# A change to a kernel

A Trainium2 kernel in raw Bass. Each change is traced through the code before it is run; then its result is given, and at the end why.

## The inputs

From the reference program:

~~~python
D_MODEL = 1024
BATCH = 1
SEQ = 256
DEPTH = 1
MIX_WIDTH = D_MODEL
HEAD_DIM = 64
ATTN_WIDTH = MIX_WIDTH // 2
N_ATTN_HEADS = ATTN_WIDTH // HEAD_DIM
CONV_WIDTH = MIX_WIDTH - ATTN_WIDTH
CONV_GROUPS = 8
CONV_KERNEL = 31
MOBA_BLOCK = 256
MOBA_TOPK = 3
Q_CHUNK = 32
N_BUCKETS = 32
MAX_DISTANCE = 1024
FFN_HIDDEN = 2816
FFN_CONV = 3
EPS = 1e-6
NEG = -1e30
kernel_name = "hymba_moba_conformer_convffn_adaln"
_drawn_inputs = setup_inputs
def setup_inputs(seed: int = 0) -> dict:
    key = jax.random.key(seed)
    ks = jax.random.split(key, 20)
    D, F = D_MODEL, FFN_HIDDEN
    n_in = 3 * ATTN_WIDTH + 2 * CONV_WIDTH
    nrm = jax.random.normal
    f32 = jnp.float32
    return {
        "x": nrm(ks[0], (BATCH, SEQ, D), f32),
        "c": nrm(ks[1], (BATCH, D), f32),
        "rel_bias": 0.5 * nrm(ks[2], (N_ATTN_HEADS, N_BUCKETS), f32),
        "ada_w": 0.5 * D ** -0.5 * nrm(ks[3], (DEPTH, D, 6 * D), f32),
        "ada_b": 0.02 * nrm(ks[4], (DEPTH, 6 * D), f32),
        "norm1_g": 1.0 + 0.05 * nrm(ks[5], (DEPTH, D), f32),
        "w_in": D ** -0.5 * nrm(ks[6], (DEPTH, D, n_in), f32),
        "q_norm_g": 1.0 + 0.05 * nrm(ks[7], (DEPTH, HEAD_DIM), f32),
        "k_norm_g": 1.0 + 0.05 * nrm(ks[8], (DEPTH, HEAD_DIM), f32),
        "conv_dw_w": CONV_KERNEL ** -0.5 * nrm(ks[9], (DEPTH, CONV_KERNEL, CONV_WIDTH), f32),
        "conv_dw_b": 0.02 * nrm(ks[10], (DEPTH, CONV_WIDTH), f32),
        "conv_norm_g": 1.0 + 0.05 * nrm(ks[11], (DEPTH, CONV_WIDTH), f32),
        "conv_norm_b": 0.02 * nrm(ks[12], (DEPTH, CONV_WIDTH), f32),
        "w_out": MIX_WIDTH ** -0.5 * nrm(ks[13], (DEPTH, MIX_WIDTH, D), f32),
        "norm2_g": 1.0 + 0.05 * nrm(ks[14], (DEPTH, D), f32),
        "w_up": D ** -0.5 * nrm(ks[15], (DEPTH, D, 2 * F), f32),
        "ffn_dw_w": FFN_CONV ** -0.5 * nrm(ks[16], (DEPTH, FFN_CONV, 2 * F), f32),
        "ffn_dw_b": 0.02 * nrm(ks[17], (DEPTH, 2 * F), f32),
        "w_down": F ** -0.5 * nrm(ks[18], (DEPTH, F, D), f32),
    }
def setup_inputs(seed=0):
    import zlib
    import numpy as np
    out = dict(_drawn_inputs(seed))
    spreads = {}
    factors = {'rel_bias': 2.933,
     'ada_b': 2.775,
     'norm1_g': 6.585,
     'q_norm_g': 8.0,
     'k_norm_g': 8.0,
     'conv_dw_b': 8.0,
     'conv_norm_g': 7.189,
     'conv_norm_b': 29.733,
     'norm2_g': 3.757,
     'ffn_dw_b': 8.0}
    for name, (base, spread) in spreads.items():
        noise = np.random.default_rng([zlib.crc32(name.encode()), seed]).standard_normal(out[name].shape)
        drawn = base * np.exp(spread * noise) if base else spread * noise
        out[name] = __import__('jax').numpy.asarray(drawn.astype(out[name].dtype))
    for name, factor in factors.items():
        out[name] = (out[name] * factor).astype(out[name].dtype)
    return out
~~~

## The kernel

This version passes the check below. Parts that the changes do not touch are left out, as marked.

~~~python
import math
from contextlib import ExitStack
import numpy as np
import concourse.bass as bass
from concourse import mybir
D_MODEL, SEQ = 1024, 256
HEADS, HEAD_DIM = 8, 64
CONV_TAPS, FFN_TAPS = 31, 3
FFN_HIDDEN = 2816
N_BUCKETS, MAX_DISTANCE = 32, 1024
EPS, NEG = 1e-6, -1e30
P = 128
KT = D_MODEL // P
ST = SEQ // P
CT = D_MODEL // 2 // P
FT = FFN_HIDDEN // P
SLOT = 2048
# ... lines 18 to 20 left out
    if _i + 1 < FT // 2:
        UP_DOWN += [("up", 2 * _i + 2), ("up", 2 * _i + 3)]
    UP_DOWN += [("down", _i)]
ADA_AFTER = {("conv", 2): 1, ("conv", 3): 1, ("qk", 0): 1, ("qk", 1): 1, ("qk", 2): 1, ("qk", 3): 2}
# ... lines 25 to 31 stand in the diff
    if _s not in STREAM:
        STREAM.append(_s)
    for _ in range(ADA_AFTER.get(_s, 0)):
        STREAM.append(("ada", _ada))
        _ada += 1
ADA_LATE = range(_ada, 3 * KT)
# ... lines 38 to 48 stand in the diff
for _name, _n in [("c", KT), ("norm1_g", KT), ("norm2_g", KT), ("sh1_b", KT), ("sc1_b", KT), ("sh2_b", KT),
                  ("sc2_b", KT), ("conv_w", CT * CONV_TAPS), ("conv_b", CT), ("gn_g", CT), ("gn_b", CT),
                  ("ffn_w", 2 * FT * FFN_TAPS), ("ffn_b", 2 * FT), ("q_g", 1), ("k_g", 1)]:
    COLS[_name] = (_at, _n)
    _at += _n
N_COLS = _at
TAPS = [(t, i) for p in (0, 2) for i in range(CONV_TAPS) for t in (p, p + 1)]
# ... lines 56 to 65 left out
def hymba_layer(nc, stream, x_t, x_rows, cols_in, ada_b_gates, rel_bias, out):
    f32, f32r = mybir.dt.float32, mybir.dt.float32r
    ALU, ACT = mybir.AluOpType, mybir.ActivationFunctionType
    toeplitz_rows = nc.dram_tensor("toeplitz_rows", [HEADS, 384], f32, kind="Internal").ap()
    ctx = ExitStack()
    with ctx:
        def sb(name, shape, dt=f32):
            return ctx.enter_context(nc.sbuf_tensor(name, shape, dt))
        def sem(name):
            return ctx.enter_context(nc.semaphore(name))
        bank = [ctx.enter_context(nc.psum_tensor(f"bank{i}", [P, 512], f32)) for i in range(8)]
        raw = sb("raw", [P, RAW, SLOT])
        w_hi = sb("w_hi", [P, PARTS, SLOT], f32r)
        w_lo = sb("w_lo", [P, PARTS, SLOT], f32r)
        xt = sb("xt", [P, KT, SEQ])
        xmod = sb("xmod", [P, KT, SEQ])
        act_hi = sb("act_hi", [P, KT, SEQ], f32r)
        act_lo = sb("act_lo", [P, KT, SEQ], f32r)
# ... lines 84 to 93 left out
        ident = sb("ident", [P, P])
        ones = sb("ones", [P, P])
# ... lines 96 to 100 left out
        bias_rows = sb("bias_rows", [HEADS, 384])
        bias = sb("bias", [P, HEADS, SEQ])
        glu_gate = sb("glu_gate", [P, 2, SEQ])
        glu = sb("glu", [P, CT, SEQ + CONV_TAPS - 1])
        conv = sb("conv", [P, CT, SEQ])
# ... lines 106 to 128 left out
        att_rows = glu_gate[:, :, 0:P]
# ... lines 130 to 132 left out
        out_rows = xmod[:, :, :].rearrange("p (i a) b -> p i (a b)", i=2 * ST)
        hid_hi = sb("hid_hi", [P, 4, SEQ], f32r)
        hid_lo = sb("hid_lo", [P, 4, SEQ], f32r)
        eps = sb("eps", [P, 1])
        spare = sb("spare", [P, 2])
        raw_ready = [sem(f"raw_ready{i}") for i in range(RAW)]
        cols_ready, xt_left, xt_right, xr_ready = (sem(s) for s in ("cols_ready", "xt_left", "xt_right", "xr_ready"))
        gates_b_ready, table_ready = sem("gates_b_ready"), sem("table_ready")
        rows_filled, rows_stored, bias_ready = sem("rows_filled"), sem("rows_stored"), sem("bias_ready")
        norm1_copied, norm1_turned, norm1_read, norm1_scale = (
            sem(s) for s in ("norm1_copied", "norm1_turned", "norm1_read", "norm1_scale"))
        qk_rs_hi, gn_rs_hi, groups_ready = sem("qk_rs_hi"), sem("gn_rs_hi"), sem("groups_ready")
        pool_step, ones_ready, consts_ready = sem("pool_step"), sem("ones_ready"), sem("consts_ready")
        ada_used, w_used = sem("ada_used"), sem("w_used")
# ... lines 147 to 154 stand in the diff
        xn_full, xn_hi, xn_lo, xn_lo_pool = (sem(s) for s in ("xn_full", "xn_hi", "xn_lo", "xn_lo_pool"))
        sig_ready, glu_ready = sem("sig_ready"), sem("glu_ready")
        tap = sem("tap")
        qk_raw, qk_sq_ready, qk_ssq, qk_std, qk_inverted, qk_turned, qk_rs, qk_bc, qk_normed = (
            sem(s) for s in ("qk_raw", "qk_sq_ready", "qk_ssq", "qk_std", "qk_inverted", "qk_turned", "qk_rs", "qk_bc", "qk_normed"))
        v_ready, rinv_ready, xhat_ready, mixed = sem("v_ready"), sem("rinv_ready"), sem("xhat_ready"), sem("mixed")
        scores, biased, peaked, exped, inverted, turned, turned_copied, attended, att_scaled, att_turned, att_hi, att_lo = (
            sem(s) for s in ("scores", "biased", "peaked", "exped", "inverted", "turned", "turned_copied", "attended",
                             "att_scaled", "att_turned", "att_hi", "att_lo"))
        gn_mean, gn_centred, gn_sq, gn_ssq, gn_std, gn_inverted, gn_turned, gn_rs, gn_bc, gn_scaled, gn_silu, mix_hi, mix_lo = (
            sem(s) for s in ("gn_mean", "gn_centred", "gn_sq", "gn_ssq", "gn_std", "gn_inverted", "gn_turned", "gn_rs", "gn_bc", "gn_scaled",
                             "gn_silu", "mix_hi", "mix_lo"))
        x2_part, x2_left, x2_right, x2_sq, x2_sq_last, x2_half, x2_std, x2_rs, x2_diag, x2_turned, xn2_full, xn2_hi, xn2_lo, xn2_lo_pool = (
            sem(s) for s in ("x2_part", "x2_left", "x2_right", "x2_sq", "x2_sq_last", "x2_half", "x2_std", "x2_rs", "x2_diag", "x2_turned",
                             "xn2_full", "xn2_hi", "xn2_lo", "xn2_lo_pool"))
        tap2, tap1, tap0, gated, hidden, hid_hi_ready, hid_lo_ready, down_done = (
            sem(s) for s in ("tap2", "tap1", "tap0", "gated", "hidden", "hid_hi_ready", "hid_lo_ready", "down_done"))
        out_part, out_ready, out_left, stored = sem("out_part"), sem("out_ready"), sem("out_left"), sem("stored")
        def col(name, i=0):
            a, _ = COLS[name]
# ... lines 175 to 178 left out
        def slot(kind, i):
            return raw[:, AT[kind, i] % RAW, :]
        def arrived(eng, kind, i):
            n = AT[kind, i]
            eng.wait_ge(raw_ready[n % RAW], 16 * (n // RAW + 1))
        def parts(m):
# ... lines 185 to 191 stand in the diff
        HIGH_AT_HEAD = {0: SP_AT["out", 0], 1: SP_AT["out", 1], 4: SP_AT["out", 2], 7: SP_AT["out", 3]}
        LOW_AT_HEAD = {2: SP_AT["out", 0], 3: SP_AT["out", 1], 5: SP_AT["out", 2]}
        block = ctx.enter_context(nc.Block())
        @block.sync
        def _(sp):
            sp.dma_start(xt[:, 0:KT // 2, :], x_t[:, 0:KT // 2, :]).then_inc(xt_left, 16)
            sp.dma_start(xt[:, KT // 2:, :], x_t[:, KT // 2:, :]).then_inc(xt_right, 16)
            sp.dma_start(cols[:, :], cols_in).then_inc(cols_ready, 16)
            for n, (kind, i) in enumerate(STREAM):
                if n >= RAW:
                    k0, i0 = STREAM[n - RAW]
                    if k0 == "ada":
                        sp.wait_ge(ada_used, i0 + 1)
                    else:
                        sp.wait_ge(lo_done, SP_AT[k0, i0] + 1)
                        if SP_AT[k0, i0] in POOL_LOW:
                            sp.wait_ge(lo_rest, POOL_LOW.index(SP_AT[k0, i0]) + 1)
                sp.dma_start(raw[:, n % RAW, :], stream[n]).then_inc(raw_ready[n % RAW], 16)
                if (kind, i) == ("v", 1):
                    sp.wait_ge(rows_stored, 16)
                    sp.dma_start(bias[:, :, :], bass.AP(toeplitz_rows.tensor, 0, [[1, P], [384, HEADS], [1, SEQ]])
# ... lines 213 to 224 left out
        def _(pool):
# ... lines 226 to 230 left out
            chained(nc.gpsimd.memset(eps[:, :], EPS))
            nc.gpsimd.memset(ones[:, :], 1.0).then_inc(ones_ready, 1)
            pool.dma_start(table[:, :], rel_bias).then_inc(table_ready, 16)
            chained(nc.gpsimd.memset(half_mean[:, :], 0.0))
            chained(nc.gpsimd.memset(glu[:, :, 0:CONV_TAPS - 1], 0.0))
            chained(nc.gpsimd.memset(groups[:, :, :], 0.0))
            chained(nc.gpsimd.memset(to_group[:, :, :], 0.0))
            chained(nc.gpsimd.memset(ident[:, :], 0.0))
# ... lines 239 to 246 left out
            chained(nc.gpsimd.affine_select(out=ident[:, :], in_=ident[:, :], compare_op=ALU.not_equal, fill=1.0,
# ... lines 248 to 251 left out
            buckets = bucket_ranges()
            pool.wait_ge(table_ready, 16)
            nc.gpsimd.memset(bias_rows[:, 0:P - 1], NEG).then_inc(rows_filled, 1)
            nc.gpsimd.memset(bias_rows[:, 383:384], NEG).then_inc(rows_filled, 1)
            def fill_rows(some):
                for b, lo, hi in some:
# ... lines 258 to 284 stand in the diff
                    gn_square(1)
                low_rest(m)
            pool.wait_ge(xr_ready, 16)
            for t in range(ST):
                pool.wait_ge(x2_part, 2 * t + 1)
                nc.gpsimd.tensor_tensor(xr[:, t, 0:512], xr[:, t, 0:512], tmp[:, 2 * t, :], ALU.add).then_inc(x2_left, 1)
            for k in range(1, KT, 2):
                pool.wait_ge(xn2_hi, k + 1)
                nc.gpsimd.tensor_tensor(act_lo[:, k, :], xt[:, k, :], act_hi[:, k, :].bitcast(f32),
                                        ALU.subtract).then_inc(xn2_lo_pool, 1)
# ... lines 295 to 298 left out
        def _(act):
            def split_hi(m):
                if m >= len(SPLIT):
                    return
                arrived(act, *SPLIT[m])
                if m >= PARTS:
                    act.wait_ge(w_used, m - PARTS + 1)
                nc.scalar.activation(w_hi[:, m % PARTS, :], slot(*SPLIT[m]), ACT.Copy).then_inc(hi_done, 1)
            act.wait_ge(ones_ready, 1)
# ... lines 308 to 313 stand in the diff
            act.wait_ge(consts_ready, 1)
            nc.scalar.activation(from_group[:, :, :], groups, ACT.Copy).then_inc(groups_ready, 1)
            def copy_rows(k):
                act.wait_ge(ada_used, k + 1)
                if k >= 2:
                    act.wait_ge(norm1_turned, k - 1)
                nc.scalar.activation(mod_rows[:, (k % 2) * 2 * P:(k % 2 + 1) * 2 * P], bank[2 + k % 2][:, 0:2 * P],
                                     ACT.Copy).then_inc(norm1_copied, 1)
            act.wait_ge(ssq_ready, 1)
            nc.scalar.activation(rms[:, :], bank[7][:, 0:SEQ], ACT.Sqrt, scale=1.0 / D_MODEL,
                                 bias=eps[:, :]).then_inc(rms_ready, 1)
            def xn_high(k):
                act.wait_ge(xhat_ready, k + 1)
# ... lines 327 to 351 stand in the diff
                if j >= 2:
                    act.wait_ge(qk_ssq, j - 1)
                nc.scalar.activation(qk_sq[:, j % 2, :], bank[j % 2][:, :], ACT.Square).then_inc(qk_sq_ready, 1)
            def after(m):
                kind, i = SPLIT[m]
                if kind == "conv":
                    conv_gate(i)
                elif kind == "qk":
                    qk_raw_out(i)
                    if i == CT - 1:
                        act.wait_ge(qk_ssq, CT)
                        nc.scalar.activation(qk_stat[:, :], bank[6][:, 0:ST * 16], ACT.Sqrt, scale=1.0 / HEAD_DIM,
                                             bias=eps[:, :]).then_inc(qk_std, 1)
            for m in range(SP_AT["v", 1] + 1):
                if m >= 1:
                    after(m - 1)
                if 1 <= m <= SP_AT["v", 1] - 2:
                    split_hi(m + 2)
            def exps(h):
                for t, (a, b, _) in enumerate(ROWS):
# ... lines 372 to 375 left out
            def turn_copy(h):
# ... lines 377 to 379 left out
                nc.scalar.activation(prob_t[:, h % 2, :], bank[2][:, 0:384], ACT.Copy).then_inc(turned_copied, 1)
            def att_hi_part(j):
                act.wait_ge(att_turned, j + 1)
                nc.scalar.activation(act_hi[:, j, :], bank[5][:, SEQ:], ACT.Copy).then_inc(att_hi, 1)
            def gn_deviation():
                act.wait_ge(gn_ssq, 1)
                nc.scalar.activation(gn_stat[:, :], bank[6][:, 0:ST * 8], ACT.Sqrt, scale=1.0 / 64,
                                     bias=eps[:, :]).then_inc(gn_std, 1)
            def gate_out(n):
                act.wait_ge(gate_bc, n + 1)
                nc.scalar.activation(gate[:, 0, n * 512:n * 512 + 512], bank[4][:, :], ACT.Copy).then_inc(gate_ready, 1)
            def mod_rows_out():
                act.wait_ge(ada_used, 3 * KT)
                nc.scalar.activation(mod_rows[:, :], bank[7][:, :], ACT.Copy).then_inc(mod_rows_ready, 1)
            def gn_swish():
                for j in range(CT):
                    act.wait_ge(gn_scaled, j + 1)
                    nc.scalar.activation(xmod[:, CT + j, :], conv[:, j, :], ACT.Silu, bias=col("gn_b", j)).then_inc(gn_silu, 1)
            nc.scalar.activation(half2[:, 0:1], eps[:, :], ACT.Exp)
            act.wait_ge(w_used, SP_AT["v", 1] + 1)
            for t in range(ST):
                nc.scalar.activation(v[:, t, :], bank[4 + t][:, :], ACT.Copy).then_inc(v_ready, 1)
# ... lines 402 to 423 left out
            for i in range(2 * ST):
# ... lines 425 to 435 left out
                if i % 2 == 0:
                    act.wait_ge(x2_sq, i + 1)
                    nc.scalar.activation(half2[:, t:t + 1], ssq2[:, i:i + 1], ACT.Identity, scale=1.0 / D_MODEL,
                                         bias=eps[:, :]).then_inc(x2_half, 1)
# ... lines 440 to 444 left out
            for n in range(2):
                act.wait_ge(gate_bc, n + 3)
                nc.scalar.activation(gate[:, 1, n * 512:n * 512 + 512], bank[4 + n][:, :], ACT.Copy).then_inc(gate2_ready, 1)
# ... lines 448 to 452 left out
            def tap_two(t):
                act.wait_ge(w_used, SP_AT["up", t] + 1)
# ... lines 455 to 463 left out
            def hid_high(t):
                act.wait_ge(hidden, t + 1)
                if t >= 4:
                    act.wait_ge(w_used, SP_AT["down", t // 2 - 2] + 1)
                nc.scalar.activation(hid_hi[:, t % 4, :], hid[:, t % 2, :], ACT.Copy).then_inc(hid_hi_ready, 1)
            m0 = SP_AT["up", 0]
            for m in range(m0, len(SPLIT)):
                done = m > m0 and SPLIT[m - 1][0] == "up"
                if done:
                    tap_two(SPLIT[m - 1][1])
                if m > m0:
                    split_hi(m + 2)
                if done:
                    gate_silu(SPLIT[m - 1][1])
                    hid_high(SPLIT[m - 1][1])
# ... lines 479 to 481 left out
        def _(dve):
            def split_lo(m):
                if m >= len(SPLIT):
                    return
                dve.wait_ge(hi_done, m + 1)
                arrived(dve, *SPLIT[m])
                if m >= PARTS:
                    dve.wait_ge(w_used, m - PARTS + 1)
                cut = slice(0, POOL_FROM if m in POOL_LOW else SLOT)
# ... lines 491 to 510 stand in the diff
                dve.wait_ge(xn_hi, k + 1)
                nc.vector.tensor_tensor(act_lo[:, k, :], xmod[:, k, :], act_hi[:, k, :].bitcast(f32),
                                        ALU.subtract).then_inc(xn_lo, 1)
            def norm1_columns(k):
# ... lines 515 to 520 left out
                nc.vector.scalar_tensor_tensor(scale[:, 0, k:k + 1], scale[:, 0, k:k + 1], 1.0, col("norm1_g", k), ALU.add,
                                               ALU.mult).then_inc(norm1_scale, 1)
                dve.wait_ge(norm1_scale, k + 1)
            def norm2_columns():
                dve.wait_ge(mod_cols_ready, 1)
                turned_rows = bank[0][:, :].rearrange("p (j q r) -> p q j r", j=4, q=4)
                nc.vector.tensor_tensor(shift[:, 1, :].rearrange("p (q j) -> p q j", q=2), turned_rows[:, 0:2, :, 0],
                                        cols_of("sh2_b").rearrange("p (q j) -> p q j", q=2), ALU.add)
                nc.vector.tensor_tensor(scale[:, 1, :].rearrange("p (q j) -> p q j", q=2), turned_rows[:, 2:4, :, 0],
                                        cols_of("sc2_b").rearrange("p (q j) -> p q j", q=2), ALU.add).then_inc(mod_cols_read, 1)
                dve.wait_ge(mod_cols_read, 1)
# ... lines 532 to 551 stand in the diff
                    j, i = TAPS[n_tap]
                    if glus[0] <= j:
                        return
                    w = col("conv_w", j * CONV_TAPS + i)
                    if i == 0:
                        dve.wait_ge(glu_ready, j + 1)
                        nc.vector.tensor_scalar(conv_sum(j), glu[:, j, 0:SEQ], w, col("conv_b", j), ALU.mult,
                                                ALU.add).then_inc(tap, 1)
                    else:
                        dve.wait_ge(tap, TAPS.index((j, i - 1)) + 1)
                        to = conv_sum(j) if i < CONV_TAPS - 1 else conv[:, j, :]
                        nc.vector.scalar_tensor_tensor(to, glu[:, j, i:i + SEQ], w, conv_sum(j),
                                                       ALU.mult, ALU.add).then_inc(tap, 1)
                    done_taps[0] = n_tap + 1
            def after(m):
# ... lines 567 to 573 stand in the diff
            for m in range(SP_AT["v", 0] + 1):
                if m >= 1:
                    after(m - 1)
                if 1 <= m <= SP_AT["v", 1] - 2:
                    split_lo(m + 2)
                if 2 <= m < SP_AT["v", 0]:
                    taps(14)
            def gn_centre(g):
                dve.wait_ge(gn_mean, g + 1)
                dve.wait_ge(tap, PAIR_TAPS[g])
                both = conv[:, 2 * g:2 * g + 2, :].rearrange("p a b -> p (a b)")
                nc.vector.tensor_tensor(both, both, bank[GN_BANK[g]][:, :], ALU.subtract).then_inc(gn_centred, 1)
            def gn_scale():
                dve.wait_ge(gn_sq, 2)
                for j in range(CT):
                    dve.wait_ge(gn_bc, j // 2 + 1)
                    half = slice((j % 2) * SEQ, (j % 2) * SEQ + SEQ)
                    nc.vector.scalar_tensor_tensor(conv[:, j, :], conv[:, j, :], col("gn_g", j),
                                                   bank[GN_BANK[j // 2]][:, half], ALU.mult, ALU.mult).then_inc(gn_scaled, 1)
            def mix_parts():
                for j in range(CT):
                    dve.wait_ge(gn_silu, j + 1)
                    nc.vector.tensor_copy(act_hi[:, CT + j, :], xmod[:, CT + j, :]).then_inc(mix_hi, 1)
                for j in range(CT):
                    dve.wait_ge(mix_hi, j + 1)
                    nc.vector.tensor_tensor(act_lo[:, CT + j, :], xmod[:, CT + j, :], act_hi[:, CT + j, :].bitcast(f32),
                                            ALU.subtract).then_inc(mix_lo, 1)
            def qk_normalise(j):
                dve.wait_ge(qk_bc, j + 1)
                dve.wait_ge(qk_raw, j + 1)
                for part, gain in enumerate((q_gain[:, :], col("k_g"))):
                    cut = slice(part * SEQ, (part + 1) * SEQ)
                    nc.vector.scalar_tensor_tensor(qk[:, j, cut], qk[:, j, cut], gain, bank[j % 2][:, cut], ALU.mult,
                                                   ALU.mult).then_inc(qk_normed, 1)
# ... lines 608 to 613 left out
            nc.vector.tensor_tensor(rstd_lo[:, :], bank[6][0:16, SEQ:2 * SEQ], rstd_hi[:, :].bitcast(f32),
                                    ALU.subtract).then_inc(qk_rs, 1)
# ... lines 616 to 625 left out
            def add_bias(h):
# ... lines 627 to 634 left out
                nc.vector.tensor_scalar(npeak[:, 2 * h:2 * h + 2], peak[:, 2 * h:2 * h + 2], -1.0, None,
                                        ALU.mult).then_inc(peaked, 1)
# ... lines 637 to 648 left out
            def att_lo_part(j):
                dve.wait_ge(att_hi, j + 1)
                nc.vector.tensor_tensor(act_lo[:, j, :], bank[5][:, SEQ:], act_hi[:, j, :].bitcast(f32),
                                        ALU.subtract).then_inc(att_lo, 1)
# ... lines 653 to 655 left out
            for h in range(HEADS):
# ... lines 657 to 669 left out
                elif h == 4:
# ... lines 671 to 675 left out
                    nc.vector.tensor_tensor(rstd_lo[0:8, :], bank[6][0:8, SEQ:2 * SEQ], rstd_hi[0:8, :].bitcast(f32),
                                            ALU.subtract).then_inc(gn_rs, 1)
# ... lines 678 to 689 left out
            def x2_diagonal(t):
# ... lines 691 to 693 left out
                nc.vector.tensor_scalar(diag[:, t, :], ident[:, :], rinv2[:, t:t + 1], None, ALU.mult).then_inc(x2_diag, 1)
            def gated_mixer(i):
                half = slice((i % 2) * 512, (i % 2) * 512 + 512)
                dve.wait_ge(mixed, i + 1)
                nc.vector.tensor_tensor(tmp[:, i, :], bank[OUT_BANK[i]][:, :], gate[:, 0, half], ALU.mult).then_inc(x2_part, 1)
# ... lines 699 to 706 left out
            nc.vector.tensor_tensor_reduce(out_rows[:, 2 * ST - 1, :], xr[:, ST - 1, 512:], xr[:, ST - 1, 512:], 1.0, 0.0,
                                           ALU.mult, ALU.add, ssq2[:, 2 * ST - 1:]).then_inc(x2_sq_last, 1)
            x2_diagonal(1)
            m, cut = SP_AT["up", 1], slice(0, SHARED_K * 2 * P)
            dve.wait_ge(hi_done, m + 1)
            arrived(dve, "up", 1)
            dve.wait_ge(w_used, m - PARTS + 1)
            nc.vector.tensor_tensor(w_lo[:, m % PARTS, cut], slot("up", 1)[:, cut], w_hi[:, m % PARTS, cut].bitcast(f32),
                                    ALU.subtract).then_inc(lo_shared, 1)
            for k in range(KT):
                dve.wait_ge(xn2_full, k + 1)
                nc.vector.tensor_copy(act_hi[:, k, :], xt[:, k, :]).then_inc(xn2_hi, 1)
                if k % 2 == 1:
                    dve.wait_ge(xn2_hi, k)
                    nc.vector.tensor_tensor(act_lo[:, k - 1, :], xt[:, k - 1, :], act_hi[:, k - 1, :].bitcast(f32),
                                            ALU.subtract).then_inc(xn2_lo, 1)
            cut = slice(SHARED_K * 2 * P, SLOT)
            nc.vector.tensor_tensor(w_lo[:, m % PARTS, cut], slot("up", 1)[:, cut], w_hi[:, m % PARTS, cut].bitcast(f32),
                                    ALU.subtract).then_inc(lo_done, 1)
            def earlier_taps(t):
                for g in range(2):
                    dve.wait_ge(tap2, 2 * t + g + 1)
                    nc.vector.scalar_tensor_tensor(ug[:, t % 2, g, 1:], bank[4 + 2 * (t % 2) + g][:, 0:SEQ - 1],
                                                   col("ffn_w", (g * FT + t) * FFN_TAPS + 1), ug[:, t % 2, g, 1:],
                                                   ALU.mult, ALU.add).then_inc(tap1, 1)
                for g in range(2):
                    dve.wait_ge(tap1, 2 * t + g + 1)
                    nc.vector.scalar_tensor_tensor(ug[:, t % 2, g, 2:], bank[4 + 2 * (t % 2) + g][:, 0:SEQ - 2],
                                                   col("ffn_w", (g * FT + t) * FFN_TAPS), ug[:, t % 2, g, 2:],
                                                   ALU.mult, ALU.add).then_inc(tap0, 1)
            def gate_hidden(t):
# ... lines 738 to 740 left out
                nc.vector.tensor_tensor(hid[:, t % 2, :], ug[:, t % 2, 0, :], silu_g[:, t % 2, :],
                                        ALU.mult).then_inc(hidden, 1)
            def hid_low(t):
                dve.wait_ge(hid_hi_ready, t + 1)
                if t >= 4:
                    dve.wait_ge(w_used, SP_AT["down", t // 2 - 2] + 1)
                nc.vector.tensor_tensor(hid_lo[:, t % 4, :], hid[:, t % 2, :], hid_hi[:, t % 4, :].bitcast(f32),
                                        ALU.subtract).then_inc(hid_lo_ready, 1)
# ... lines 749 to 758 left out
            for i in range(2 * ST - 1):
# ... lines 760 to 763 left out
                nc.vector.tensor_tensor(tmp[:, i % 2, :], bank[i][:, :], gate[:, 1, half], ALU.mult).then_inc(out_part, 1)
# ... lines 765 to 768 left out
            for a in (0, 256):
                nc.vector.tensor_tensor(tmp[:, 1, a:a + 256], bank[2 * ST - 1][:, a:a + 256], gate[:, 1, 512 + a:768 + a],
                                        ALU.mult).then_inc(out_part, 1)
# ... lines 772 to 775 left out
        def _(pe):
# ... lines 777 to 784 left out
            def acts(k, a, n):
                return act_hi[:, k, a:a + n], act_lo[:, k, a:a + n]
            def ready(m):
                pe.wait_ge(lo_done, m + 1)
                pe.wait_ge(hi_done, m + 1)
                if m in POOL_LOW:
                    pe.wait_ge(lo_rest, POOL_LOW.index(m) + 1)
            def ada(n, to):
                arrived(pe, "ada", n)
# ... lines 794 to 796 left out
                for q in range(4):
                    last = nc.tensor.matmul(bank[to][32 * q:32 * q + 32, :], silu_c[:, k:k + 1].to_broadcast([P, 32]),
                                            slot("ada", n)[:, 512 * q:512 * q + 512], start=(k == 0), stop=(k == KT - 1))
                last.then_inc(ada_used, 1)
            def turn_mod_rows(to):
                for j in range(4):
                    last = nc.tensor.transpose(bank[to][:, j * P:(j + 1) * P], mod_rows[:, j * P:(j + 1) * P], ident[:, :])
# ... lines 804 to 815 stand in the diff
                arrived(pe, "ada", k)
                if k >= 2:
                    pe.wait_ge(norm1_copied, k - 1)
                for i in range(2):
                    for q in range(4):
                        kk = 2 * q + i
                        last = nc.tensor.matmul(bank[2 + k % 2][32 * q:32 * q + 32, 0:2 * P],
                                                silu_c[:, kk:kk + 1].to_broadcast([P, 32]),
                                                slot("ada", k)[:, 2 * P * kk:2 * P * (kk + 1)], start=(i == 0), stop=(i == 1))
                last.then_inc(ada_used, 1)
            def ada_columns(k):
                pe.wait_ge(norm1_copied, k + 1)
                if k == 1:
                    pe.wait_ge(rms_ready, 1)
                if k >= 2:
                    pe.wait_ge(norm1_read, k - 1)
                for g in range(2):
                    a = (2 * (k % 2) + g) * P
                    last = nc.tensor.matmul(bank[6 + k % 2][:, 2 * k + g:2 * k + g + 1], mod_rows[:, a:a + P], pick[:, :],
                                            start=True, stop=True)
# ... lines 836 to 851 stand in the diff
                    if k == KT - 1:
                        last.then_inc(w_used, 1)
# ... lines 854 to 880 stand in the diff
                    for k in range(KT):
                        last = product(bank[to][:, c * SEQ:(c + 1) * SEQ], weights(m, k * 2 * P + c * P, P),
                                       acts(k, 0, SEQ), k == 0, k == KT - 1)
                last.then_inc(w_used, 1)
            ada_at = [KT]
            def later_ada(after):
                for _ in range(ADA_AFTER.get(after, 0)):
                    ada(ada_at[0], 2)
                    ada_at[0] += 1
# ... lines 890 to 897 stand in the diff
                for t in range(ST):
                    for part in range(2):
                        a = t * 16 + part * 8 + 2 * j
                        last = nc.tensor.matmul(bank[6][:, a:a + 2],
# ... lines 902 to 904 left out
            def qk_turn():
                pe.wait_ge(qk_inverted, 1)
                for t in range(ST):
                    last = nc.tensor.transpose(bank[6][0:16, SEQ + t * P:SEQ + (t + 1) * P],
                                               qk_inv[:, t * 16:(t + 1) * 16], ident[:, :])
                last.then_inc(qk_turned, 1)
            for j in range(CT):
# ... lines 912 to 918 stand in the diff
                if j >= 1:
                    qk_squares(j - 1)
                later_ada(("qk", j))
            def qk_spread(j):
# ... lines 923 to 926 left out
                else:
                    pe.wait_ge(qk_sq_ready, CT)
# ... lines 929 to 933 left out
            def gn_means(g):
                pe.wait_ge(tap, PAIR_TAPS[g])
                for c in range(2):
                    last = nc.tensor.matmul(bank[GN_BANK[g]][:, c * SEQ:(c + 1) * SEQ], half_mean[:, :],
                                            conv[:, 2 * g + c, :], start=True, stop=True)
                last.then_inc(gn_mean, 1)
            def gn_squares():
                for c in range(CT):
                    pe.wait_ge(gn_sq, c // 2 + 1)
                    for t in range(ST):
                        a = t * 8 + 2 * c
                        last = nc.tensor.matmul(bank[6][:, a:a + 2], xmod[:, c, t * P:(t + 1) * P],
                                                to_group[:, 0, 0:2], start=True, stop=True)
                last.then_inc(gn_ssq, 1)
            def gn_turn():
                pe.wait_ge(gn_inverted, 1)
                for t in range(ST):
                    last = nc.tensor.transpose(bank[6][0:8, SEQ + t * P:SEQ + (t + 1) * P], gn_inv[:, t * 8:(t + 1) * 8],
                                               ident[:, :])
# ... lines 953 to 975 left out
            v_half(0, 1).then_inc(w_used, 1)
# ... lines 977 to 984 left out
            v_half(1, 1).then_inc(w_used, 1)
            def head_scores(h):
                j, r = h // 2, slice(64 * (h % 2), 64 * (h % 2) + 64)
                pe.wait_ge(qk_normed, max(2 * (j + 1), 2 * CT if h < 2 else 0))
# ... lines 989 to 1022 left out
            def out_part(i, banks=range(2 * ST)):
                m, k = SP_AT["out", i // 2], OUT_TILES[i]
                ready(m)
                if k >= CT:
                    pe.wait_ge(mix_lo, k - CT + 1)
# ... lines 1028 to 1039 left out
            for h in range(HEADS):
# ... lines 1041 to 1064 left out
                elif h == 6:
                    pe.wait_ge(gn_scaled, CT)
                    out_part(0, [1, 2])
                    out_part(1, [1, 2]).then_inc(w_used, 1)
# ... lines 1069 to 1071 left out
            out_part(3).then_inc(w_used, 1)
# ... lines 1073 to 1076 left out
            out_part(5).then_inc(w_used, 1)
# ... lines 1078 to 1081 left out
            nc.tensor.transpose(bank[2][:, 0:P], ident[:, :], ident[:, :]).then_inc(w_used, 1)
            pe.wait_ge(att_lo, CT)
# ... lines 1084 to 1096 left out
            def up_pair():
                ready(SP_AT["up", 0])
                pe.wait_ge(hi_done, SP_AT["up", 1] + 1)
# ... lines 1100 to 1114 left out
                last.then_inc(w_used, 1)
# ... lines 1116 to 1118 left out
                last.then_inc(w_used, 1)
            def up(t):
# ... lines 1121 to 1127 left out
                last.then_inc(w_used, 1)
            def down(i):
# ... lines 1130 to 1143 left out
                if i < FT // 2 - 1:
                    last.then_inc(w_used, 1)
# ... lines 1146 to 1148 left out
def _layout(x, c, rel_bias, ada_w, ada_b, norm1_g, w_in, q_norm_g, k_norm_g, conv_dw_w, conv_dw_b, conv_norm_g,
# ... lines 1150 to 1157 left out
    ada = a["ada_w"][0].reshape(KT, P, 12, 512)
# ... lines 1159 to 1215 left out
~~~

## The check

Each version is built for the chip and then run in the instruction-level simulator with its race detector on. The run must end, and the outputs must be finite and agree with the reference within bounds. A version can fail by a data race, a semaphore race, a deadlock, NaN or inf, wrong values, a read of memory that it has not written, or a refusal by the build. The simulator fills memory that was never written with NaN and refuses most reads of bytes that still belong to an earlier tile.

## Change 1, to the kernel above

~~~diff
--- before.py
+++ after.py
@@ -25,7 +25,7 @@
 ADA_AT_HEAD = (1, 2, 1)
 SHARED_K = 3
 FIRST = 2
-STREAM = [("ada", 0), ("conv", 0), ("ada", 1), ("ada", 2), ("conv", 1),
+STREAM = [("ada", 0), ("conv", 0), ("ada", 1), ("conv", 1), ("ada", 2),
           ("ada", 3), ("ada", 4), ("ada", 5), ("ada", 6), ("ada", 7), ("conv", 2)]
 _ada = KT
 for _s in [("conv", j) for j in range(FIRST, CT)] + [("qk", j) for j in range(CT)] + [("v", 0), ("v", 1)]:
@@ -38,11 +38,13 @@
 STREAM += [("ada", n) for n in ADA_LATE] + [("out", j) for j in range(4)] + UP_DOWN
 OUT_TILES = [0, 1, 2, 4, 5, 6, 7, 3]
 SPLIT = [x for x in STREAM if x[0] != "ada"]
-POOL_LOW = range(3, 13)
+POOL_LOW = range(1, 13)
 AT = {x: n for n, x in enumerate(STREAM)}
 SP_AT = {x: m for m, x in enumerate(SPLIT)}
 RAW, PARTS = 6, 3
 PIECE = SLOT // 4
+CONV_OF = (0, 1, 6, 1)
+FIRST_PIECE = 3 * SLOT // 8
 POOL_FROM = 1280
 COLS = {}
 _at = 0
@@ -147,8 +149,8 @@
         lo_rest, lo_shared = sem("lo_rest"), sem("lo_shared")
         hi_piece, lo_piece = sem("hi_piece"), sem("lo_piece")
         hi_done, lo_done = sem("hi_done"), sem("lo_done")
-        silu_c_ready, xsq_left, xsq_right, ssq_ready, rms_ready = (
-            sem(s) for s in ("silu_c_ready", "xsq_left", "xsq_right", "ssq_ready", "rms_ready"))
+        silu_c_ready, xsq_left, xsq_right, xsq_last, ssq_ready, rms_ready = (
+            sem(s) for s in ("silu_c_ready", "xsq_left", "xsq_right", "xsq_last", "ssq_ready", "rms_ready"))
         mod_rows_ready, mod_cols_ready = sem("mod_rows_ready"), sem("mod_cols_ready")
         mod_cols_read = sem("mod_cols_read")
         gate_bc, gate_ready, gate2_ready = sem("gate_bc"), sem("gate_ready"), sem("gate2_ready")
@@ -185,7 +187,6 @@
             return w_hi[:, m % PARTS, :], w_lo[:, m % PARTS, :]
         def conv_sum(j):
             return bank[CONV_BANK[j // 2]][:, (j % 2) * SEQ:(j % 2) * SEQ + SEQ]
-        POOL_LOWS = 5
         ROWS = [(0, P, P), (P, 384, 0)]
         GN_BANK = (6, 3)
         OUT_BANK = (4, 3, 6, 7)
@@ -258,27 +259,22 @@
                     n = hi - lo + 1
                     nc.gpsimd.tensor_copy(bias_rows[:, P - 1 + lo:P + hi],
                                           table[:, b:b + 1].to_broadcast([HEADS, n])).then_inc(rows_filled, 1)
-            for k in range(POOL_LOWS):
-                if 1 <= k <= 3:
-                    fill_rows(buckets[9 * (k - 1):9 * k])
-                pool.wait_ge(xn_full, k + 1)
-                pool.wait_ge(xn_hi, k + 1)
-                nc.gpsimd.tensor_tensor(act_lo[:, k, :], xmod[:, k, :], act_hi[:, k, :].bitcast(f32),
-                                        ALU.subtract).then_inc(xn_lo_pool, 1)
-            fill_rows(buckets[27:])
-            pool.wait_ge(rows_filled, 2 + len(buckets))
-            pool.dma_start(toeplitz_rows, bias_rows[:, :]).then_inc(rows_stored, 16)
             def low_rest(m):
                 pool.wait_ge(hi_done, m + 1)
                 arrived(pool, *SPLIT[m])
-                pool.wait_ge(w_used, m - PARTS + 1)
+                if m >= PARTS:
+                    pool.wait_ge(w_used, m - PARTS + 1)
                 nc.gpsimd.tensor_tensor(w_lo[:, m % PARTS, POOL_FROM:], slot(*SPLIT[m])[:, POOL_FROM:],
                                         w_hi[:, m % PARTS, POOL_FROM:].bitcast(f32), ALU.subtract).then_inc(lo_rest, 1)
             def gn_square(g):
                 pool.wait_ge(gn_centred, g + 1)
                 nc.gpsimd.tensor_tensor(xmod[:, 2 * g:2 * g + 2, :], conv[:, 2 * g:2 * g + 2, :],
                                         conv[:, 2 * g:2 * g + 2, :], ALU.mult).then_inc(gn_sq, 1)
-            for m in POOL_LOW:
+            low_rest(1)
+            fill_rows(buckets)
+            pool.wait_ge(rows_filled, 2 + len(buckets))
+            pool.dma_start(toeplitz_rows, bias_rows[:, :]).then_inc(rows_stored, 16)
+            for m in POOL_LOW[1:]:
                 if m == SP_AT["out", 0]:
                     gn_square(0)
                 elif m == SP_AT["out", 2]:
@@ -308,6 +304,8 @@
             nc.scalar.activation(spare[:, 0:1], eps[:, :], ACT.Silu)
             act.wait_ge(xt_left, 16)
             nc.scalar.activation(xmod[:, 0:KT // 2, :], xt[:, 0:KT // 2, :], ACT.Square).then_inc(xsq_left, 1)
+            act.wait_ge(xt_right, 16)
+            nc.scalar.activation(xmod[:, KT // 2:KT - 2, :], xt[:, KT // 2:KT - 2, :], ACT.Square).then_inc(xsq_right, 1)
             act.wait_ge(cols_ready, 16)
             nc.scalar.activation(silu_c[:, :], cols_of("c"), ACT.Silu).then_inc(silu_c_ready, 1)
             nc.scalar.activation(spare[:, 1:2], eps[:, :], ACT.Sqrt)
@@ -327,25 +325,32 @@
                 act.wait_ge(norm1_scale, k + 1)
                 nc.scalar.activation(act_hi[:, k, :], xt[:, k, :], ACT.Identity, scale=scale[:, 0, k:k + 1],
                                      bias=shift[:, 0, k:k + 1]).then_inc(xn_hi, 1)
-            def split_hi_first(m):
+            def hi_first_piece(m, n):
                 arrived(act, *SPLIT[m])
-                nc.scalar.activation(w_hi[:, m, 0:PIECE], slot(*SPLIT[m])[:, 0:PIECE], ACT.Copy).then_inc(hi_piece, 1)
-                nc.scalar.activation(w_hi[:, m, PIECE:], slot(*SPLIT[m])[:, PIECE:], ACT.Copy).then_inc(hi_done, 1)
+                nc.scalar.activation(w_hi[:, m, 0:n], slot(*SPLIT[m])[:, 0:n], ACT.Copy).then_inc(hi_piece, 1)
+            def hi_other_piece(m, n):
+                nc.scalar.activation(w_hi[:, m, n:], slot(*SPLIT[m])[:, n:], ACT.Copy).then_inc(hi_done, 1)
             copy_rows(0)
-            split_hi_first(0)
-            for k in range(KT):
-                if k == 3:
-                    split_hi_first(1)
-                if k >= 1:
-                    copy_rows(k)
-                if k == KT - 1:
-                    split_hi(FIRST)
+            hi_first_piece(0, PIECE)
+            xn_high(0)
+            hi_other_piece(0, PIECE)
+            copy_rows(1)
+            hi_first_piece(1, PIECE)
+            xn_high(1)
+            hi_other_piece(1, PIECE)
+            for k in range(2, KT):
+                copy_rows(k)
+                if k == KT - 2:
+                    hi_first_piece(FIRST, FIRST_PIECE)
+                elif k == KT - 1:
+                    hi_other_piece(FIRST, FIRST_PIECE)
                 xn_high(k)
+            nc.scalar.activation(spare[:, 0:1], eps[:, :], ACT.Sigmoid)
             def conv_gate(j):
                 act.wait_ge(w_used, SP_AT["conv", j] + 1)
                 if j >= 2:
                     act.wait_ge(glu_ready, j - 1)
-                nc.scalar.activation(glu_gate[:, j % 2, :], bank[j % 2][:, 0:SEQ], ACT.Sigmoid).then_inc(sig_ready, 1)
+                nc.scalar.activation(glu_gate[:, j % 2, :], bank[CONV_OF[j]][:, 0:SEQ], ACT.Sigmoid).then_inc(sig_ready, 1)
             def qk_raw_out(j):
                 act.wait_ge(w_used, SP_AT["qk", j] + 1)
                 nc.scalar.activation(qk[:, j, :], bank[j % 2][:, :], ACT.Copy).then_inc(qk_raw, 1)
@@ -491,20 +496,22 @@
                 nc.vector.tensor_tensor(w_lo[:, m % PARTS, cut], slot(*SPLIT[m])[:, cut],
                                         w_hi[:, m % PARTS, cut].bitcast(f32), ALU.subtract).then_inc(lo_done, 1)
             dve.wait_ge(xt_right, 16)
-            nc.vector.tensor_tensor(xmod[:, KT // 2:, :], xt[:, KT // 2:, :], xt[:, KT // 2:, :], ALU.mult).then_inc(xsq_right, 1)
+            nc.vector.tensor_tensor(xmod[:, KT - 2:, :], xt[:, KT - 2:, :], xt[:, KT - 2:, :], ALU.mult).then_inc(xsq_last, 1)
             dve.wait_ge(rms_ready, 1)
             nc.vector.reciprocal(rinv[:, :], rms[:, :]).then_inc(rinv_ready, 1)
             dve.wait_ge(rinv_ready, 1)
             dve.wait_ge(xt_left, 16)
             dve.wait_ge(cols_ready, 16)
             nc.vector.tensor_scalar(q_gain[:, :], col("q_g"), HEAD_DIM ** -0.5, None, ALU.mult)
-            def split_lo_first(m):
+            def lo_first_piece(m, n):
                 arrived(dve, *SPLIT[m])
                 dve.wait_ge(hi_piece, m + 1)
-                nc.vector.tensor_tensor(w_lo[:, m, 0:PIECE], slot(*SPLIT[m])[:, 0:PIECE], w_hi[:, m, 0:PIECE].bitcast(f32),
+                nc.vector.tensor_tensor(w_lo[:, m, 0:n], slot(*SPLIT[m])[:, 0:n], w_hi[:, m, 0:n].bitcast(f32),
                                         ALU.subtract).then_inc(lo_piece, 1)
+            def lo_other_piece(m, n):
                 dve.wait_ge(hi_done, m + 1)
-                nc.vector.tensor_tensor(w_lo[:, m, PIECE:], slot(*SPLIT[m])[:, PIECE:], w_hi[:, m, PIECE:].bitcast(f32),
+                to = POOL_FROM if m in POOL_LOW else SLOT
+                nc.vector.tensor_tensor(w_lo[:, m, n:to], slot(*SPLIT[m])[:, n:to], w_hi[:, m, n:to].bitcast(f32),
                                         ALU.subtract).then_inc(lo_done, 1)
             def xn_low(k):
                 dve.wait_ge(xn_full, k + 1)
@@ -532,20 +539,35 @@
                 nc.vector.scalar_tensor_tensor(scale[:, 1, :], scale[:, 1, :], 1.0, cols_of("norm2_g"), ALU.add,
                                                ALU.mult).then_inc(mod_cols_read, 1)
                 dve.wait_ge(mod_cols_read, 2)
-            for k in range(KT):
+            def xhat(k):
                 nc.vector.tensor_tensor(xt[:, k, :], xt[:, k, :], rinv[:, :], ALU.mult).then_inc(xhat_ready, 1)
+            def xn(k):
                 norm1_columns(k)
                 dve.wait_ge(xhat_ready, k + 1)
                 nc.vector.tensor_scalar(xmod[:, k, :], xt[:, k, :], scale[:, 0, k:k + 1], shift[:, 0, k:k + 1],
                                         ALU.mult, ALU.add).then_inc(xn_full, 1)
-                if k >= POOL_LOWS:
-                    xn_low(k)
-                if k == 0:
-                    split_lo_first(0)
-                elif k == 2:
-                    split_lo_first(1)
-                elif k == KT - 1:
-                    split_lo(FIRST)
+            xhat(0)
+            xn(0)
+            lo_first_piece(0, PIECE)
+            xn_low(0)
+            xhat(1)
+            xhat(2)
+            xn(1)
+            lo_first_piece(1, PIECE)
+            xn_low(1)
+            lo_other_piece(0, PIECE)
+            xhat(3)
+            lo_other_piece(1, PIECE)
+            xn(2)
+            xn_low(2)
+            for k in range(3, KT):
+                if k + 1 < KT:
+                    xhat(k + 1)
+                xn(k)
+                xn_low(k)
+                if k == KT - 2:
+                    lo_first_piece(FIRST, FIRST_PIECE)
+            lo_other_piece(FIRST, FIRST_PIECE)
             done_taps, glus = [0], [0]
             def taps(n):
                 for n_tap in range(done_taps[0], min(done_taps[0] + n, len(TAPS))):
@@ -567,7 +589,7 @@
                 kind, j = SPLIT[m]
                 if kind == "conv":
                     dve.wait_ge(sig_ready, j + 1)
-                    nc.vector.tensor_tensor(glu[:, j, CONV_TAPS - 1:], bank[4 + j if j < FIRST else j % 2][:, SEQ:2 * SEQ],
+                    nc.vector.tensor_tensor(glu[:, j, CONV_TAPS - 1:], bank[4 + j if j < FIRST else CONV_OF[j]][:, SEQ:2 * SEQ],
                                             glu_gate[:, j % 2, :], ALU.mult).then_inc(glu_ready, 1)
                     glus[0] += 1
             dve.wait_ge(consts_ready, 1)
@@ -804,12 +826,12 @@
                 last.then_inc(mod_cols_ready, 1)
             def keep_clock(n, to):
                 for _ in range(n):
-                    nc.tensor.transpose(bank[to][:, 0:P], ident[:, :], ident[:, :])
+                    nc.tensor.matmul(bank[to][:, 0:P], ones[:, :], ones[:, :], start=True, stop=True)
             pe.wait_ge(ones_ready, 1)
-            for _ in range(8):
+            for _ in range(10):
                 nc.tensor.matmul(bank[3][:, 0:P], ones[:, :], ones[:, :], start=True, stop=True)
             for k in range(KT):
-                pe.wait_ge(xsq_left if k < KT // 2 else xsq_right, 1)
+                pe.wait_ge(xsq_left if k < KT // 2 else xsq_right if k < KT - 2 else xsq_last, 1)
                 last = nc.tensor.matmul(bank[7][:, 0:SEQ], ones[:, :], xmod[:, k, :], start=(k == 0), stop=(k == KT - 1))
             last.then_inc(ssq_ready, 1)
             def ada_rows(k):
@@ -836,16 +858,16 @@
                 last.then_inc(norm1_turned, 1)
             def first_products(k, tiles=range(FIRST)):
                 pe.wait_ge(xn_hi, k + 1)
-                if k < POOL_LOWS:
-                    pe.wait_ge(xn_lo_pool, k + 1)
-                else:
-                    pe.wait_ge(xn_lo, k - POOL_LOWS + 1)
+                pe.wait_ge(xn_lo, k + 1)
                 for m in tiles:
                     if k == 0:
                         pe.wait_ge(lo_piece, m + 1)
                         pe.wait_ge(hi_piece, m + 1)
                     elif k == 2:
-                        ready(m)
+                        pe.wait_ge(lo_done, m + 1)
+                        pe.wait_ge(hi_done, m + 1)
+                    elif k == POOL_FROM // (2 * P) and m in POOL_LOW:
+                        pe.wait_ge(lo_rest, POOL_LOW.index(m) + 1)
                     for c in range(2):
                         last = product(bank[m + 4 * c][:, c * SEQ:(c + 1) * SEQ], weights(m, k * 2 * P + c * P, P),
                                        acts(k, 0, SEQ), k == 0, k == KT - 1)
@@ -854,27 +876,28 @@
             pe.wait_ge(silu_c_ready, 1)
             pe.wait_ge(consts_ready, 1)
             ada_rows(0)
+            keep_clock(2, 5)
             ada_columns(0)
-            keep_clock(16, 5)
+            keep_clock(8, 5)
             ada_rows(1)
             first_products(0, (0,))
+            keep_clock(2, 5)
             ada_columns(1)
+            keep_clock(6, 5)
+            first_products(0, (1,))
+            first_products(1, (0,))
             ada_rows(2)
+            first_products(1, (1,))
             ada_columns(2)
-            first_products(1, (0,))
-            first_products(2, (0,))
             ada_rows(3)
-            first_products(0, (1,))
+            keep_clock(2, 3)
             ada_columns(3)
-            first_products(1, (1,))
-            ada_rows(4)
-            first_products(2, (1,))
-            ada_columns(4)
-            for k in range(5, KT):
+            first_products(2)
+            for k in range(4, KT):
                 ada_rows(k)
-                first_products(k - 2)
+                first_products(k - 1, (0,))
                 ada_columns(k)
-            first_products(KT - 2)
+                first_products(k - 1, (1,))
             first_products(KT - 1)
             def pair(m, to):
                 for c in range(2):
@@ -890,8 +913,9 @@
             for j in range(FIRST, CT):
                 m = SP_AT["conv", j]
                 ready(m)
-                pe.wait_ge(glu_ready, j - 1)
-                pair(m, j % 2)
+                if j > FIRST:
+                    pe.wait_ge(glu_ready, j - 1)
+                pair(m, CONV_OF[j])
                 later_ada(("conv", j))
             def qk_squares(j):
                 pe.wait_ge(qk_sq_ready, j + 1)
@@ -912,7 +936,7 @@
                 m = SP_AT["qk", j]
                 ready(m)
                 if j < 2:
-                    pe.wait_ge(glu_ready, CT - 1 + j)
+                    pe.wait_ge(glu_ready, 1 + 3 * j)
                 else:
                     pe.wait_ge(qk_sq_ready, j - 1)
                 pair(m, j % 2)
~~~

### Trace

1. The diff in order.
   - STREAM swaps ("ada",2) and ("conv",1).
   - POOL_LOW becomes range(1,13). CONV_OF=(0,1,6,1) and FIRST_PIECE=768 are new.
   - Semaphore xsq_last is new, and POOL_LOWS is gone.
   - Pool drops its five act_lo subtractions, runs low_rest(1), fills all rows, then loops over POOL_LOW[1:].
   - ACT squares xt tiles 4-5. The head splits are re-sequenced, and conv_gate reads bank[CONV_OF[j]].
   - DVE squares tiles 6-7 and re-sequences xhat, xn, xn_low and the pieces. The glu product reads CONV_OF.
   - PE: keep_clock becomes a matmul, the wait on xsq_last is new, first_products is reordered, conv j=2 goes to bank 6, and the qk wait becomes 1+3j.

2. STREAM and the ring. The order is ada0, conv0, ada1, conv1, ada2, ada3, ada4, ada5, ada6, ada7, conv2, with RAW=6. Entry 6 (ada4) reuses ada0's slot and waits ada_used>=1. Entry 7 (ada5) reuses conv0's slot and waits lo_done>=1; SP_AT conv0=0 is not in POOL_LOW. Entry 8 (ada6) waits ada_used>=2. Entry 9 (ada7) reuses conv1's slot and waits lo_done>=2 and lo_rest>=1. Entry 10 (conv2) reuses ada2's slot. Does lo_done>=1 mean conv0 was read by PE? PE reads w_hi and w_lo, not raw. ACT's read of raw precedes lo_done through hi_done. This closes.

3. lo_rest indexing. POOL_LOW.index(1)=0, so conv1 is count 1 and conv2 is count 2. Pool issues m=1, then POOL_LOW[1:]=2..12, in that order. The guard `if m >= PARTS` skips w_used for m=1,2, whose w_lo parts are untouched. ready(2) waits lo_done 3, hi_done 3 and lo_rest 2. For m=3, split_lo cuts at 1280 as before.

4. Pool's waits. low_rest(1) needs hi_done>=2 and the conv1 arrival. hi_done comes from ACT hi_other_piece in order 0, 1, 2. fill_rows follows; rows_filled totals 2+len(buckets) as before. Sync waits rows_stored only after ("v",1), at the next bias DMA. That entry needs earlier ring slots, whose conv2 reuse needs lo_rest 2, produced by Pool after its store DMA is issued. Pool never waits on anything after v1 there, so no cycle forms.

5. Sum of squares. ACT writes xmod 0-3 (left), then xmod[4:6] (right). DVE writes xmod[6:8] (last). PE waits left for k<4, right for k=4,5 and last for k=6,7. After ssq_ready and rms_ready DVE overwrites xmod[:,k] in xn. Is that ordered after PE's reads? DVE waits rms_ready; ACT waited ssq_ready, which increments with the last matmul. Did DVE see xt_right before writing xt[4:]? Yes, at its start; ACT's read of xt[4:6] precedes rms_ready on ACT, where a same-engine earlier instruction has finished behind a later completion, the Trainium skill's PSUM page stating that ScalarE queues are strict FIFO. xt[6:8] is DVE's own read before, and its completion comes back to DVE through xsq_last, ssq_ready and rms_ready. xhat writes xt, so this closes.

6. DVE head. xhat(k) increments xhat_ready in k order: 0,1,2,3 then k+1. xn(1) waits xhat_ready>=2, xn(2) waits 3, and xn(k) for k=3..7 runs after xhat(k+1). Each k has one xhat, one xn and one xn_low: xhat(0..3), then xhat(4..7) from k=3..6. All eight are present. xn_lo increments in order 0..7, so PE's `xn_lo >= k+1` matches.

7. Deadlock test at the head.
   - ACT: copy_rows(0) needs ada_used 1. Then hi_first(0), and xn_high(0) needs xhat_ready 1 and norm1_scale 1, the latter after PE ada_columns(0), which needs norm1_copied 1. Then hi_other(0), then copy_rows(1).
   - PE: ada_rows(1) needs no ACT copy; first_products(0,(0,)) needs xn_hi 1, xn_lo 1, lo_piece 1, hi_piece 1. DVE reaches xn(0), lo_first(0), xn_low(0) without PE beyond columns(0). PE ada_columns(1) needs norm1_copied 2; ACT reaches it.
   - first_products(0,(1,)) needs hi_piece 2 and lo_piece 2: ACT hi_first(1) precedes xn_high(1); DVE xn(1) needs columns(1), then lo_first(1). first_products(1,(0,)) needs xn_hi 2 and xn_lo 2.
   - ada_rows(2) needs norm1_copied>=1. ada_columns(2) needs copy 3; ACT has passed xn_high(1). Its norm1_read>=1 is met.
   - ada_rows(3) needs norm1_copied 2, columns(3) needs copy 4. ACT copy_rows(3) comes after xn_high(2), which needs norm1_scale 3, from columns(2). DVE xn(2) follows lo_other(1), needing hi_done 2, given.
   - first_products(2) waits lo_done 2 and hi_done 2, met. ada_rows(4..7) each precede columns(k) alike. copy_rows(7) follows xn_high(6). first_products(k-1) needs xn_low(k-1), which DVE does before anything needing columns(k). At k=5, product k=5 is the first use past column 1280 (5*256=1280), with lo_rest>=1. All meet.

8. PSUM at the head. first_products uses banks m+4c: 0,4 and 1,5. keep_clock(…,5) writes bank[5][:,0:128] with start=True. Does that meet the open group of tile 1, whose c=1 half is bank[5][:,256:512]? The Trainium skill says first_mm clears the bits of the whole bank, so a later accumulation would overwrite. The order: keep_clock 2, 8, 2, 6 in bank 5 all precede first_products(0,(1,)), which opens bank 5. After it keep_clock uses bank 3. The n=2 call after ada_rows(3) targets bank 3.

9. Bank 3 contents. ada_rows(k) writes bank[2+k%2][:,0:256]. ada_rows(3) writes bank 3 columns 0:256, then keep_clock(2,3) overwrites columns 0:128 of bank 3 with ones-by-ones, that is 128.0, before copy_rows(3) reads `bank[2 + k % 2][:, 0:2 * P]`. Does anything separate them? `last.then_inc(ada_used, 1)` fires at the end of ada_rows(3); ACT's copy_rows(3) waits ada_used>=4 and reads at once. keep_clock on PE has no wait. So PE writes bank 3 while ACT reads the same bytes: either ACT reads 128.0 or it collides.

10. Is the printed keep_clock truly unguarded? Its body is `nc.tensor.matmul(bank[to][:, 0:P], ones[:, :], ones[:, :], start=True, stop=True)` with no wait_ge. PE's only earlier wait of ACT is norm1_copied>=2 in ada_rows(3), covering copy 1 in bank 3, not copy 3. norm1_copied>=4 comes after, in ada_columns(3). So the write and the read on bank 3 are unordered.

11. Remaining places. conv2 now goes to bank 6, whose ada_columns columns (k even) are read by DVE norm1_columns; xn_lo>=7 in first_products(6) orders those reads, since norm1_columns(6) precedes xn_low(6). conv2's gate reads bank 6. conv3 to bank 1 waits glu_ready>=2, after conv1's sigmoid. qk 0 to bank 0 waits glu_ready 1, qk 1 to bank 1 waits 4, both sound. Later bank-6 uses by qk_squares fall after qk 1's glu_ready 4 wait, since the j=1 trip issues qk_squares(0) after its pair. lo_other(FIRST) writes w_lo[2,768:1280] while Pool fills the rest.

12. Weighing. Steps 9 and 10 give an unordered PE write against an ACT read of bank 3 columns 0:128 on every schedule, because no semaphore stands between them; wrong numbers would be the consequence of the same clash. With the detector on, the forecast is a data race on bank 3 between keep_clock(2, 3) and copy_rows(3).

Verdict before the run: it fails with a data race (chance of passing: 4 in 100).

### Result

The version failed with a data race.

~~~text
PsumBankConflict: PSUM bank conflict (core 0): Activation READ(bank3) and the earlier PE WRITE(bank3) both use PSUM bank 3, partitions 0-31, and nothing orders them: the earlier instruction is PE instruction #100 and engine Activation is only synchronized with PE instructions through #98.
Prior Instruction I-2129 :  PE Matmult out=[dt.float32@bank3_set:[[512, 128], [1, 128]]] in=[dt.float32@ones_set:[[128, 128], [1, 128]], dt.float32@ones_set:[[128, 128], [1, 128]]] start_tensor_calc=True stop_tensor_calc=True tile_size=(128, 128) tile_position=(0, 0) 
Current Instruction I-393 : ACT Activation wait:S[norm1_turned]>=2 out=[dt.float32@mod_rows_set+256:[[512, 128], [1, 256]]] in=[dt.float32@bank3_set:[[512, 128], [1, 256]], 0, 1, 0] func=ActivationFunctionType.Copy  update:S[norm1_copied]++1
~~~

## Trying a fix

Steps 9 and 10 found this: PE #100 is the second matmul of `keep_clock(2, 3)`, while `copy_rows(3)`, the read with `norm1_turned>=2`, is synchronized only through #98. The filler needs a bank without a pending reader. Bank 2 is free, since `ada_columns(2)` waited for `norm1_copied>=3`.

~~~diff
--- before.py
+++ after.py
@@ -891,5 +891,5 @@
             ada_columns(2)
             ada_rows(3)
-            keep_clock(2, 3)
+            keep_clock(2, 2)
             ada_columns(3)
             first_products(2)
~~~

The filler now follows PE's wait for `copy_rows(2)`, the last reader of bank 2. `ada_rows(4)` overwrites its columns with `start=True` before `copy_rows(4)` may read. Banks 0, 1, 4 and 5, with open sums, stay untouched. No count or space changes. The other printed fillers use bank 5 before tile 1 opens it. The remaining risk is a fault that the head conflict hid, in the bank 6 reuse or left-out lines. Chance of passing: 85 in 100.

The patched version passed the check.

The run confirms that with `keep_clock(2, 2)` the head's fillers no longer meet an unordered reader, and that the rest of the change, the reuse of bank 6 included, passes this check; the patched version was not run on a chip. The patch cures the fault. It adds no wait and gives up nothing: two matmuls still stand between `ada_rows(3)` and `ada_columns(3)`. The printed code shows no other place to mend.

## Why change 1 failed

A semaphore raised before an instruction cannot order that instruction against the reader it releases; this follows from the printed waits and increments. Before the change the head's only `keep_clock` call wrote bank 5, which ACT does not read there, so in the head bank 3 held modulation rows alone from `ada_rows(1)` on.

On a chip (not run), by the Trainium skill's PSUM page, a TensorE write that meets a ScalarE read of one bank and quadrant at the same time raises a collision, and the read mostly returns wrong data. Even without overlap in time, the filler could leave 128.0 where modulation rows belong.

The trace in hindsight. Step 9 decided it, and step 12 named the pair that the message reports.

Step 10 is false in "PE's only earlier wait of ACT is norm1_copied>=2": `ada_columns(2)` stands before `ada_rows(3)` and waits for norm1_copied>=3, and `first_products` waits for xn_hi and hi_piece. None covers `copy_rows(3)`, so the finding stands.

Step 9 is incomplete: `copy_rows(3)` also waits for norm1_turned>=2, already raised by `ada_columns(1)`, and "either ACT reads 128.0 or it collides" leaves out the order in which ACT finishes its read first. The missing order is the fault in every case.

Step 6 is false in "xn(k) for k=3..7 runs after xhat(k+1)": the guard `if k + 1 < KT` gives no xhat(8), so this holds for k=3..6.

Step 11's ordering of the `norm1_columns` reads of bank 6 rests partly on left-out lines. The patched version differs in one printed line, so under this check it settles the doubts in steps 2 to 8 and 11.

To carry over. When filler matmuls are added to a PE stream, list the last writer and pending reader of their target PSUM bank at that point: a semaphore raised before the filler may already release that reader. Choose a bank with no open sum and no pending result, whose earlier readers PE has waited for or which has none.
